# Pool-branch weight product on float16 pairs, staged in the x buffer, with the first-tile weight schedule reordered

A Trainium2 kernel in Tile, reviewed for correctness before it was run.

## The reference

~~~python
import math
import jax, jax.numpy as jnp
from jax import lax
import numpy as np
D_MODEL = 1024
BATCH = 1
SEQ = 4096
DEPTH = 1
D_MIX = D_MODEL
D_ATTN = D_MIX // 2
D_POOL = D_MIX - D_ATTN
HEAD_DIM = 64
N_Q_HEADS = D_ATTN // HEAD_DIM
N_KV_HEADS = 2
Q_PER_KV = N_Q_HEADS // N_KV_HEADS
D_KV = N_KV_HEADS * HEAD_DIM
WINDOW = 128
BLOCK = 128
N_BUCKETS = 32
MAX_DISTANCE = 128
POOL_WINDOWS = (2, 4, 8, 16)
N_POOL_GROUPS = len(POOL_WINDOWS)
POOL_GROUP = D_POOL // N_POOL_GROUPS
D_IN = 2 * D_ATTN + 2 * D_KV + 2 * D_POOL
EPS = 1e-6
NEG = -1e30
kernel_name = "hymba_bidir_swa_pool_hybrid"
def rmsnorm(x, g):
    xf = x.astype(jnp.float32)
    y = xf * lax.rsqrt(jnp.mean(xf * xf, axis=-1, keepdims=True) + EPS)
    return (y * g.astype(jnp.float32)).astype(x.dtype)
def t5_bucket(rel):
    nb = N_BUCKETS // 2
    max_exact = nb // 2
    ret = jnp.where(rel > 0, nb, 0)
    n = jnp.abs(rel)
    nf = jnp.maximum(n, 1).astype(jnp.float32)
    large = max_exact + (jnp.log(nf / max_exact) / math.log(MAX_DISTANCE / max_exact)
                         * (nb - max_exact)).astype(jnp.int32)
    large = jnp.minimum(large, nb - 1)
    return ret + jnp.where(n < max_exact, n, large)
def banded_attention(q, k, v, rel_bias, sink):
    B, S = q.shape[0], q.shape[1]
    nb = S // BLOCK
    qb = q.reshape(B, nb, BLOCK, N_KV_HEADS, Q_PER_KV, HEAD_DIM)
    pad = ((0, 0), (BLOCK, BLOCK), (0, 0), (0, 0))
    kp = jnp.pad(k, pad).reshape(B, nb + 2, BLOCK, N_KV_HEADS, HEAD_DIM)
    vp = jnp.pad(v, pad).reshape(B, nb + 2, BLOCK, N_KV_HEADS, HEAD_DIM)
    kw = jnp.concatenate([kp[:, :-2], kp[:, 1:-1], kp[:, 2:]], axis=2)
    vw = jnp.concatenate([vp[:, :-2], vp[:, 1:-1], vp[:, 2:]], axis=2)
    scale = HEAD_DIM ** -0.5
    s = jnp.einsum('bnqkgd,bnskd->bnkgqs', qb, kw).astype(jnp.float32) * scale
    qi = jnp.arange(BLOCK)[:, None]
    kj = jnp.arange(3 * BLOCK)[None, :]
    rel = (kj - BLOCK) - qi
    bias = rel_bias.astype(jnp.float32)[t5_bucket(rel)]
    bias = jnp.transpose(bias, (2, 0, 1)).reshape(N_KV_HEADS, Q_PER_KV, BLOCK, 3 * BLOCK)
    key_pos = jnp.arange(nb)[:, None] * BLOCK - BLOCK + jnp.arange(3 * BLOCK)[None, :]
    valid = (jnp.abs(rel) <= WINDOW)[None] & ((key_pos >= 0) & (key_pos < S))[:, None, :]
    s = jnp.where(valid[None, :, None, None], s + bias[None, None], NEG)
    sk = sink.astype(jnp.float32).reshape(1, 1, N_KV_HEADS, Q_PER_KV, 1, 1)
    m = jnp.maximum(jnp.max(s, axis=-1, keepdims=True), sk)
    p = jnp.exp(s - m)
    p = p / (jnp.sum(p, axis=-1, keepdims=True) + jnp.exp(sk - m))
    o = jnp.einsum('bnkgqs,bnskd->bnqkgd', p.astype(v.dtype), vw)
    return o.reshape(B, S, N_Q_HEADS * HEAD_DIM)
def multiscale_pool(u, pool_w, pool_scale):
    B, S, _ = u.shape
    uf = u.astype(jnp.float32)
    c = jnp.concatenate([jnp.zeros((B, 1, D_POOL), jnp.float32), jnp.cumsum(uf, axis=1)], axis=1)
    t = jnp.arange(S)
    outs = []
    for gi, w in enumerate(POOL_WINDOWS):
        left = w // 2
        right = w - 1 - left
        lo = jnp.maximum(t - left, 0)
        hi = jnp.minimum(t + right + 1, S)
        sl = slice(gi * POOL_GROUP, (gi + 1) * POOL_GROUP)
        cg = c[..., sl]
        mean = (cg[:, hi] - cg[:, lo]) / (hi - lo).astype(jnp.float32)[None, :, None]
        outs.append(mean - uf[..., sl])
    y = jnp.stack(outs, axis=2)
    y = jnp.einsum('bsgc,gcd->bsgd', y, pool_w.astype(jnp.float32)).reshape(B, S, D_POOL)
    return (y * pool_scale.astype(jnp.float32)).astype(u.dtype)
def setup_inputs(seed: int = 0) -> dict:
    key = jax.random.key(seed)
    ks = jax.random.split(key, 10)
    f32 = jnp.float32
    x = jax.random.normal(ks[0], (BATCH, SEQ, D_MODEL), f32)
    pre_norm_g = 1.0 + 0.05 * jax.random.normal(ks[1], (DEPTH, D_MODEL), f32)
    w_in = jax.random.normal(ks[2], (DEPTH, D_MODEL, D_IN), f32) * D_MODEL ** -0.5
    rel_bias = 0.5 * jax.random.normal(ks[3], (N_BUCKETS, N_Q_HEADS), f32)
    attn_sink = 0.5 * jax.random.normal(ks[4], (DEPTH, N_Q_HEADS), f32)
    pool_w = jax.random.normal(ks[5], (DEPTH, N_POOL_GROUPS, POOL_GROUP, POOL_GROUP), f32) * POOL_GROUP ** -0.5
    pool_scale = 1.0 + 0.1 * jax.random.normal(ks[6], (DEPTH, D_POOL), f32)
    w_out = jax.random.normal(ks[7], (DEPTH, D_MIX, D_MODEL), f32) * D_MIX ** -0.5
    post_norm_g = 1.0 + 0.05 * jax.random.normal(ks[8], (DEPTH, D_MODEL), f32)
    return {"x": x, "pre_norm_g": pre_norm_g, "w_in": w_in, "rel_bias": rel_bias,
            "attn_sink": attn_sink, "pool_w": pool_w, "pool_scale": pool_scale,
            "w_out": w_out, "post_norm_g": post_norm_g}
def reference(x, pre_norm_g, w_in, rel_bias, attn_sink, pool_w, pool_scale, w_out, post_norm_g):
    B, S, _ = x.shape
    splits = [D_ATTN, D_ATTN + D_KV, D_ATTN + 2 * D_KV,
              2 * D_ATTN + 2 * D_KV, 2 * D_ATTN + 2 * D_KV + D_POOL]
    for l in range(DEPTH):
        h = rmsnorm(x, pre_norm_g[l])
        proj = jnp.einsum('bsd,de->bse', h, w_in[l])
        q, k, v, g_a, u_p, g_p = jnp.split(proj, splits, axis=-1)
        q = q.reshape(B, S, N_Q_HEADS, HEAD_DIM)
        k = k.reshape(B, S, N_KV_HEADS, HEAD_DIM)
        v = v.reshape(B, S, N_KV_HEADS, HEAD_DIM)
        a = banded_attention(q, k, v, rel_bias, attn_sink[l]) * jax.nn.silu(g_a)
        p = multiscale_pool(u_p, pool_w[l], pool_scale[l]) * jax.nn.silu(g_p)
        mixed = jnp.einsum('bse,ed->bsd', jnp.concatenate([a, p], axis=-1), w_out[l])
        x = x + rmsnorm(mixed, post_norm_g[l])
    return x
_drawn_inputs = setup_inputs
def setup_inputs(seed=0):
    import zlib
    import numpy as np
    out = dict(_drawn_inputs(seed))
    spreads = {}
    factors = {'attn_sink': 8.0}
    for name, (base, spread) in spreads.items():
        noise = np.random.default_rng([zlib.crc32(name.encode()), seed]).standard_normal(out[name].shape)
        drawn = base * np.exp(spread * noise) if base else spread * noise
        out[name] = __import__('jax').numpy.asarray(drawn.astype(out[name].dtype))
    for name, factor in factors.items():
        out[name] = (out[name] * factor).astype(out[name].dtype)
    return out
~~~

## The kernel before

This version passed the check below.

Parts that the change does not touch are left out, as marked.

~~~python
from contextlib import ExitStack
import numpy as np
import concourse.bass as bass
import concourse.tile as tile
from concourse import mybir
from concourse._compat import with_exitstack
F32 = mybir.dt.float32
F16 = mybir.dt.float16
BF16 = mybir.dt.bfloat16
I32 = mybir.dt.int32
AF = mybir.ActivationFunctionType
ALU = mybir.AluOpType
PSUM = bass.MemoryType.PSUM
DRAM = bass.MemoryType.DRAM
P = 128
S = 4096
D = 1024
KT = D // P
T = 512
NM = S // T
NB = S // P
BPM = T // P
NH = 8
PT_BUFS = 3
QH = 64
PN_BUFS = 2
QR = 32
NK = 2 * P + QR
NC = 3 * P + 1
BW = 3 * P + 2
W_BUFS = 6
EPS = 1e-6
NEG = -1e30
NF = 4 * P
FR = 32
A_GP, A_GA, A_U = 0, 4, 8
B_K, B_V, B_Q = 0, 1, 2
SB = 12
O11, O12, O21, O22, OT1, OT2, OT4, OT3 = range(8)
HK = KT // 2
UT = 2 * P
NU = S // UT
H_SCALE = 2.0**9
HALF = 2 * P
X_SQ = 1.0 / (D**0.5 * H_SCALE)
W_SCALE = 2.0**14
QKV_EVAC = 2.0**-13
UP_EVAC = 2.0**-35
GA_SCALE = 2.0**-35
P_SCALE = 2.0**14
@with_exitstack
def hybrid_layer(ctx: ExitStack, tc, io, out):
    nc = tc.nc
    ctx.enter_context(nc.allow_low_precision("float16 pairs that carry a float32"))
    const = ctx.enter_context(tc.tile_pool(name="const", bufs=1))
    comm = ctx.enter_context(tc.tile_pool(name="comm", bufs=2))
    dram = ctx.enter_context(tc.tile_pool(name="dram", bufs=1, space=DRAM))
    gemm = ctx.enter_context(tc.tile_pool(name="gemm", bufs=1, space=PSUM))
    banks = [0]
    def bank(name):
        banks[0] += 1
        return gemm.tile([P, T], F32, name=name, tag=f"acc{banks[0] % 3}")
    g_pre = const.tile([P, KT], F32, name="g_pre")
    nc.sync.dma_start(g_pre, io["g_pre"])
    mhalf = const.tile([P, 1], F32, name="mhalf")
    nc.vector.memset(mhalf, -0.5)
    raw = const.tile([P, W_BUFS, D], F32, name="raw")
    yflat = const.tile([P, NH * BW + D], F32, name="ybig")
    ybig = yflat[:, : 4 * D].rearrange("p (s d) -> p s d", s=4)
    xt = const.tile([P, 3, 2, 2, HK, HALF], F16, name="xt")
    raw16 = raw.rearrange("p s d -> p (s d)").bitcast(F16)
    wa = const.tile([P, 3, 2, 7 * HK, HALF], F16, name="wa")
    wa_rows = wa.rearrange("p q a (s k) c -> p (q a) s (k c)", s=7)
# ... lines 74 to 76 left out
    wq_a = raw16[:, 7 * D : 11 * D].rearrange("p (s a j k c) -> p s a j k c", s=2, a=2, j=2, k=HK)
    kk = [raw.rearrange("p s d -> p (s d)")[:, 22 * UT + UT * i : 23 * UT + UT * i] for i in range(2)]
    bias = yflat[:, : NH * BW].rearrange("p (h k) -> p h k", h=NH)
    gpost = yflat[:, NH * BW :]
    sc = const.tile([P, 18], F32, name="sc")
    isc = const.tile([P, 18], F32, name="isc")
    cg = const.tile([P, 8], F32, name="cg")
    usc = const.tile([P, 4], F32, name="usc")
    cga = const.tile([P, 2], F32, name="cga")
    invc = const.tile([P, NH], F32, name="invc")
    negc = const.tile([P, NH], F32, name="negc")
    nsink = const.tile([P, NH], F32, name="nsink")
    rowsc = const.tile([P, KT], F32, name="rowsc")
    sigma = const.tile([P, 1], F32, name="sigma")
    epss = const.tile([P, 1], F32, name="epss")
    psc = const.tile([P, 4], F32, name="psc")
# ... lines 93 to 106 left out
    FIRST = {
# ... lines 108 to 110 left out
    f_row = dram.tile([NH, 512], F32, name="f_row")
    f_scr = dram.tile([NH, FR + 1, NF], F32, name="f_scr")
    x_scr = dram.tile([NU, P, 2, 2, HK, HALF], F16, name="x_scr")
    rs_scr = dram.tile([NM, T], F32, name="rs_scr")
    yp_scr = dram.tile([NB, P, 4, P], F32, name="yp_scr")
    ga_scr = dram.tile([NB, P, 4, P], F32, name="ga_scr")
    w_scr = dram.tile([8, P, 2, HK, 512], F16, name="w_scr")
    kv_scr = dram.tile([8, P, 2, 512], F16, name="kv_scr")
    wq_scr = dram.tile([8, P, 2, 2, 512], F16, name="wq_scr")
    y_scr = dram.tile([NM, 2, P, 2, 2, HK, HALF], F16, name="y_scr")
    def load_wo(o):
        nc.sync.dma_start(wo[o], w_scr[o].rearrange("p w (h k) c -> p w h k c", h=2))
    def scale_pow(dst, n2, floor, top, op=ALU.add):
        m2 = comm.tile([P, 1], F32, name="m2", tag="m2")
        nc.vector.tensor_reduce(out=m2, in_=n2, axis=mybir.AxisListType.X, op=op)
        m3 = comm.tile([P, 1], F32, name="m3", tag="m3")
        nc.vector.tensor_scalar(
            out=m3, in0=m2, scalar1=floor, scalar2=2.0 / (top * top), op0=ALU.max, op1=ALU.mult
        )
        m4 = comm.tile([P, 1], F32, name="m4", tag="m4")
        nc.vector.tensor_scalar(
            out=m4.bitcast(I32), in0=m3.bitcast(I32), scalar1=24, scalar2=127,
            op0=ALU.logical_shift_right, op1=ALU.bitwise_xor,
        )
        nc.vector.tensor_scalar(
            out=m4.bitcast(I32), in0=m4.bitcast(I32), scalar1=23, scalar2=None,
            op0=ALU.logical_shift_left,
        )
        n = dst.shape[1]
        nc.vector.tensor_scalar(
            out=dst, in0=m4 if n == 1 else m4.to_broadcast([P, n]), scalar1=2.0**63, scalar2=None,
            op0=ALU.mult,
        )
    with ExitStack() as actx:
        pa = actx.enter_context(tc.tile_pool(name="pa", bufs=2))
        pa1 = actx.enter_context(tc.tile_pool(name="pa1", bufs=1))
        psa = actx.enter_context(tc.tile_pool(name="psa", bufs=2, space=PSUM))
        ones16 = pa1.tile([P, P], BF16, name="ones16")
        nc.vector.memset(ones16, 1.0)
        ones32 = pa1.tile([P, P], F32, name="ones32")
        nc.vector.memset(ones32, 1.0)
        cbig = pa1.tile([P, 8, T], F32, name="cbig")
        edge = pa1.tile([P, 4, 16], F32, name="edge")
        pw = pa1.tile([P, 4, P], F32, name="pw")
        wsq = pa1.tile([P, 18], F32, name="wsq")
        osq = pa1.tile([P, KT], F32, name="osq")
        raw_free, c_free = list(range(W_BUFS)), list(range(8))
        def c_get():
            return c_free.pop(0)
        E = mybir.EngineType
        now = [0.0]
        plan = []
        def due(t, fn, *args):
            plan.append((t, len(plan), fn, args))
        x_p, rs_t = {}, {}
        def first_use():
            nc.scalar.activation(pa1.tile([P, 1], F32, name="dummya"), mhalf, AF.Silu)
        def x_load(b):
            nc.sync.dma_start(ybig[:, b], io["x"][b * P : (b + 1) * P, :])
        def x_square(b, eng=None, src=None):
            junk = pa.tile([P, D], BF16, name=f"jk{b}", tag="sq")
            m, i = divmod(b, BPM)
            if i == 0:
                rs_t[m] = pa.tile([P, 2, BPM], F32, name=f"ssq{m}", tag="ssq")
            acc = rs_t[m][:, 0, i : i + 1]
            src = ybig[:, b] if src is None else src
            if eng is None:
                nc.scalar.activation(junk, src, AF.Square, scale=X_SQ, accum_out=acc)
            else:
                eng.tensor_tensor_reduce(
                    out=junk, in0=src, in1=src, scale=X_SQ**2, scalar=0.0,
                    op0=ALU.mult, op1=ALU.add, accum_out=acc,
                )
        def x_scale(m, i, n=1):
# ... lines 185 to 188 left out
            nc.gpsimd.tensor_tensor(
                out=r, in0=s, in1=mhalf if n == 1 else mhalf.to_broadcast([P, n]), op=ALU.pow
            )
        def x_pair(b):
            return (
                cbig[:, 2 * b : 2 * b + 2].rearrange("p a d -> p (a d)").bitcast(F16)
                .rearrange("p (s a d) -> p s a d", s=2, a=2)
            )
        def x_high(b):
            nc.scalar.activation(
                x_pair(b)[:, :, 0], ybig[:, b].rearrange("p (s d) -> p s d", s=2), AF.Copy,
                scale=rs_t[0][:, 1, b : b + 1],
            )
        def x_low(b):
            p = x_pair(b)
            nc.vector.scalar_tensor_tensor(
                out=p[:, :, 1], in0=ybig[:, b].rearrange("p (s d) -> p s d", s=2),
                scalar=rs_t[0][:, 1, b : b + 1], in1=p[:, :, 0], op0=ALU.mult, op1=ALU.subtract,
            )
        def x_turn(b):
            h, i = divmod(b, 2)
            nc.sync.dma_start(
                xt[:, h].rearrange("p s a k t -> p (s a k) t")[:, :, i * P : (i + 1) * P],
                x_pair(b).rearrange("p s a d -> p (s a d)"), transpose=True,
            )
        XB, WB, YB = (2, 1, 0), (0, 2, 1), (1, 0, 2)
# ... lines 215 to 220 left out
        PLACE = {
# ... lines 222 to 224 left out
        def x_nat(b):
            xn_t[b] = pa.tile([P, D], F32, name=f"xn{b}", tag="xn")
            nc.sync.dma_start(xn_t[b], io["x"][b * P : (b + 1) * P, :])
        def x_nat_square(b):
            x_square(b, None, xn_t.pop(b))
        def rs_row(m):
            nc.sync.dma_start(rs_scr[m].rearrange("(b p) -> p b", p=P), rs_t[m][:, 1])
        def rs_spread(m):
            rb_t[m] = pa1.tile([P, T], F32, name=f"rb{m}", tag="rb")
            nc.sync.dma_start(
                rb_t[m], rs_scr[m].rearrange("(o t) -> o t", o=1).to_broadcast([P, T])
            )
        def y_view(i):
            return ybig[:, i].rearrange("p (k t) -> p k t", k=HK)
        def y_load(m, i):
            h, s = divmod(i, 2)
            t0 = m * T + h * HALF
            nc.sync.dma_start(
                y_view(i),
                io["xT"][s * 512 : s * 512 + 512, t0 : t0 + HALF].rearrange(
                    "(k p) t -> p k t", p=P
                ),
            )
        def y_scale(m, i, eng=nc.vector):
            h = i // 2
            r = rb_t[m][:, h * HALF : (h + 1) * HALF].rearrange("p (o t) -> p o t", o=1)
            eng.tensor_tensor(
                out=y_view(i), in0=y_view(i), in1=r.to_broadcast([P, HK, HALF]), op=ALU.mult
            )
        def x_hi(m, name):
            c, w, i = PLACE[name]
            nc.scalar.copy(couple(m, c)[:, w, 0], y_view(i))
        def x_lo(m, name, eng=nc.vector):
            c, w, i = PLACE[name]
            o = couple(m, c)
            eng.tensor_tensor(out=o[:, w, 1], in0=y_view(i), in1=o[:, w, 0], op=ALU.subtract)
        def x_sum(name, eng=nc.vector):
            o, a, b, op = {
                "S1": (Y22, Y21, Y22, ALU.add), "S3": (Y21, Y11, Y21, ALU.subtract),
                "S2": (Y11, Y22, Y11, ALU.subtract), "S4": (Y12, Y12, Y11, ALU.subtract),
            }[name]
            eng.tensor_tensor(out=ybig[:, o], in0=ybig[:, a], in1=ybig[:, b], op=op)
        def x_store(m, h):
            if m and h:
# ... lines 269 to 273 left out
        def cast(m, name, t):
            due(t, x_hi, m, name)
            due(t + 1.2, x_lo, m, name)
        w_t, n2_t, sq_t = {}, {}, {}
        gg = pa.tile([P, KT, P], BF16, name="gg", tag="yt")
        gb = g_pre.rearrange("p (k o) -> p k o", o=1).to_broadcast([P, KT, P])
        def raw_get(key):
            w_t[key] = raw_free.pop(0)
            return raw[:, w_t[key]]
        def raw_of(key):
            if w_t[key] >= W_BUFS:
                i = 2 * (w_t[key] - W_BUFS)
                return cbig[:, i : i + 2].rearrange("p a d -> p (a d)")
            return raw[:, w_t[key]]
        def raw_k(key):
            return raw_of(key).rearrange("p (k c) -> p k c", k=KT)
        raw_wait = []
        def raw_put(key, ready=False):
            if w_t[key] >= W_BUFS:
                i = 2 * (w_t.pop(key) - W_BUFS)
                c_free.extend((i, i + 1))
                return
            raw_free.insert(0 if ready else len(raw_free), w_t.pop(key))
            if raw_wait:
                raw_load(*raw_wait.pop(0))
        def raw_load(key, src):
            if raw_free:
                nc.sync.dma_start(raw_get(key), src)
            else:
                raw_wait.append((key, src))
        def w_load(si, src):
            raw_load(si, src.rearrange("p k c -> p (k c)"))
        def w_load_c(si, i):
            w_t[si] = W_BUFS + i
            nc.sync.dma_start(raw_of(si), io["w_a"][si].rearrange("p k c -> p (k c)"))
        def gain_square():
            nc.vector.tensor_tensor(out=gg, in0=gb, in1=gb, op=ALU.mult)
        def w_fold(si):
            nc.vector.tensor_tensor(out=raw_k(si), in0=raw_k(si), in1=gb, op=ALU.mult)
        def w_fold_act(si, part):
            for k in range(4 * part, 4 * part + 4):
                nc.scalar.activation(
                    raw_k(si)[:, k], raw_k(si)[:, k], AF.Copy, scale=g_pre[:, k : k + 1]
                )
        def u_load(j):
            raw_load(("u", j), io["w_uT"][j])
        def u_prod(j, half):
            wt = raw_of(("u", j))
            pp = psa.tile([P, 4, P], F32, name=f"wup{j}_{half}", tag="wup", bufs=3)
            w_t["up", j, half] = pp
            for k in range(4):
                kk = half * 4 + k
                nc.tensor.matmul(
                    pp[:, k, :], wt[:, kk * P : (kk + 1) * P], pw[:, j], start=True, stop=True
                )
        def u_fold(j, half):
            if half == 0:
                w_t[A_U + j] = w_t.pop(("u", j))
            ks = slice(half * 4, half * 4 + 4)
            nc.vector.tensor_tensor(
                out=raw_k(A_U + j)[:, ks, :], in0=w_t.pop(("up", j, half)), in1=gb[:, ks, :],
                op=ALU.mult,
            )
        def w_square_raw(si):
            t = pa.tile([P, 2, T], F32, name=f"sq{si}", tag="gp", bufs=3)
            sq_t[si] = t.rearrange("p c t -> p (c t)").bitcast(BF16)[:, :D].rearrange(
                "p (k c) -> p k c", k=KT
            )
            nc.scalar.activation(sq_t[si], raw_k(si), AF.Square)
        def w_norm_raw(si, of):
            first = of not in n2_t
            if first:
                n2_t[of] = psa.tile([P, 2, P], F32, name=f"n2_{of}", tag="n2")
            sq = sq_t.pop(si)
            for k in range(KT):
                nc.tensor.matmul(
                    n2_t[of][:, 0 if first else 1], gg[:, k, :], sq[:, k, :],
                    start=(k == 0 and first), stop=(k == KT - 1), skip_group_check=True,
                )
        def w_square(si):
            junk = pa.tile([P, D], BF16, name=f"wj{si}", tag="sq")
            nc.scalar.activation(junk, raw_of(si), AF.Square, accum_out=wsq[:, si : si + 1])
        def norm_prod(name, rhs):
            n2_t[name] = psa.tile([P, KT], F32, name=f"n2_{name}", tag="n2")[:, : rhs.shape[1]]
            nc.tensor.matmul(n2_t[name], ones32, rhs, start=True, stop=True)
        def w_norm(si):
            norm_prod(si, wsq[:, si : si + 1])
        def pair_norm(s1):
            norm_prod(s1, wsq[:, s1 : s1 + 3 : 2])
        def w_scale(si):
            scale_pow(sc[:, si : si + 1], n2_t.pop(si), 1e-20, W_SCALE)
        def pair_scale(s1):
            n2 = n2_t.pop(s1)
            if len(n2.shape) == 3:
                scale_pow(
                    sc[:, s1 : s1 + 3 : 2], n2.rearrange("p a c -> p (a c)"), 1e-20, W_SCALE,
                    ALU.max,
                )
            else:
                scale_pow(sc[:, s1 : s1 + 3 : 2], n2, 1e-20, W_SCALE)
        def w_scaled(si):
            nc.vector.reciprocal(isc[:, si : si + 1], sc[:, si : si + 1])
        def pair_scaled(s1):
            nc.vector.reciprocal(isc[:, s1 : s1 + 3 : 2], sc[:, s1 : s1 + 3 : 2])
        def pair_gate(s1):
            nc.vector.tensor_scalar(
# ... lines 380 to 387 left out
        def gate_scale():
            nc.vector.tensor_reduce(
                out=cga[:, 0:1], in_=sc[:, A_GA : A_GA + 4], axis=mybir.AxisListType.X, op=ALU.min
            )
            nc.vector.reciprocal(cga[:, 1:2], cga[:, 0:1])
            nc.vector.tensor_scalar(
                out=cga[:, 0:1], in0=cga[:, 0:1], scalar1=GA_SCALE, scalar2=None, op0=ALU.mult
# ... lines 395 to 399 left out
        def w_high(si):
            nc.scalar.activation(w_place(si, 0), raw_k(si), AF.Copy, scale=sc[:, si : si + 1])
        def w_low(si):
            nc.vector.scalar_tensor_tensor(
                out=w_place(si, 1), in0=raw_k(si), scalar=sc[:, si : si + 1], in1=w_place(si, 0),
                op0=ALU.mult, op1=ALU.subtract,
            )
        tt_t = {}
        def t_sums(s1, eng=nc.vector):
            r1, r2 = raw_of(s1), raw_of(s1 + 2)
            b11, b21, b12, b22 = r1[:, :512], r1[:, 512:], r2[:, :512], r2[:, 512:]
            tt = tt_t[s1] = c_get(), c_get()
            t1, t2 = cbig[:, tt[0]], cbig[:, tt[1]]
            def minus(o, a, b):
                eng.tensor_tensor(out=o, in0=a, in1=b, op=ALU.subtract)
            minus(t1, b12, b11)
            minus(t2, b22, t1)
# ... lines 417 to 423 left out
        def t_src(s1, i):
            o = raw_of(s1)[:, 512 * i : 512 * i + 512] if i < 2 else cbig[:, tt_t[s1][i - 2]]
            return o.rearrange("p (k c) -> p k c", k=HK)
        def t_high(s1, i):
            nc.scalar.activation(
                t_place(s1, i, 0), t_src(s1, i), AF.Copy, scale=sc[:, s1 : s1 + 1]
            )
        def t_low(s1, i):
            nc.vector.scalar_tensor_tensor(
                out=t_place(s1, i, 1), in0=t_src(s1, i), scalar=sc[:, s1 : s1 + 1],
                in1=t_place(s1, i, 0), op0=ALU.mult, op1=ALU.subtract,
            )
            if i == 1:
# ... lines 437 to 455 left out
        KV = "kv"
# ... lines 457 to 489 left out
        def row_load():
            row_t["b"] = pa1.tile([32, NH], F32, name="rbias")
            nc.sync.dma_start(row_t["b"], io["rel_bias"])
            row_t["o"] = pa.tile([32, 512], F32, name="onehot", tag="yt")
            nc.sync.dma_start(row_t["o"], io["onehot"])
        def row_prod():
            row_t["p"] = psa.tile([NH, 512], F32, name="fp", tag="wup", bufs=3)
            nc.tensor.matmul(row_t["p"], row_t["b"], row_t["o"], start=True, stop=True)
        def row_keep():
            row_t["s"] = pa.tile([NH, 512], F32, name="fs", tag="yt")
# ... lines 500 to 507 left out
        def small_loads():
            row_t["sk"] = pa1.tile([P, NH], F32, name="sk")
# ... lines 510 to 513 left out
            row_t["m"] = pa1.tile([P, 3 * P], F32, name="mask")
# ... lines 515 to 579 left out
        def out_square(k):
            junk = pa.tile([P, D], BF16, name=f"oj{k}", tag="sq")
# ... lines 582 to 597 left out
        wo_t, wt_t = {}, {}
        def wo_load(kk):
            raw_load(("w", kk), io["w_out"][kk])
        def wo_scale(kk):
            w = raw_of(("w", kk))
            nc.scalar.activation(w, w, AF.Copy, scale=rowsc[:, kk : kk + 1])
# ... lines 604 to 645 left out
        def u_tile(m, n):
            if (m, n) not in u_t:
                u_t[m, n] = pa.tile([P, 2, T + 16], F32, name=f"u{m}_{n}", tag="u", bufs=3)
            return u_t[m, n]
        def g_tile(m, n):
            if (m, n) not in g_t:
                g_t[m, n] = pa.tile([P, 2, T], F32, name=f"gp{m}_{n}", tag="gp", bufs=3)
            return g_t[m, n]
        def ga_tile(*key):
            if key not in s_t:
                s_t[key] = pa.tile(
# ... lines 657 to 687 left out
        def pool_tile(m, j):
# ... lines 689 to 692 left out
            for lv in range(j + 1):
                n -= 1 << lv
                nxt = pa.tile([P, T + 16], F32, name=f"ws{m}_{j}_{lv}", tag="ws")
# ... lines 696 to 710 left out
            if m == NM - 1 and j > 1:
                t = pa.tile([P, D], F32, name=f"yt{m}_{j}", tag="xn")[:, :T]
            else:
                t = pa.tile([P, T], F32, name=f"yt{m}_{j}", tag="yt")
# ... lines 715 to 740 left out
        def warm_up():
            junk = psa.tile([P, 512], F32, name="warm", tag="wup", bufs=3)
# ... lines 743 to 789 left out
        QU, QP, QG = 2, 0, 1
        STEPS = (
# ... lines 792 to 795 left out
        def product(m, op, q):
            name, slot, what = STEPS[op]
            if what == "p1":
                acc_t[m, q, "a"] = gemm.tile([P, 2, HALF], F32, name=f"ch{m}_{q}", tag=f"acc{q}")
            elif what == "c11":
                acc_t[m, q, "b"] = psa.tile(
                    [P, 2, HALF], F32, name=f"pb{m}_{q}", tag="wup", bufs=3
                )
            elif what == "c22":
                acc_t[m, q, "a"] = gemm.tile([P, 2, HALF], F32, name=f"cl{m}_{q}", tag=f"acc{q}")
# ... lines 806 to 852 left out
        def plain_ga(m, n, h):
            ga_bank[n, h] = acc = (
                psa.tile([P, 2, HALF], F32, name=f"pg{n}{h}", tag="wup", bufs=3) if n
                else gemm.tile([P, 2, HALF], F32, name=f"pg{n}{h}", tag=f"acc{QG}")
            )
            i = 0
            for w in range(2):
                x = couple(m, "XW"[h])[:, w]
                for k in range(HK):
                    for wi, xi in ((0, 0), (1, 0), (0, 1)):
                        for c in range(2):
                            nc.tensor.matmul(
                                acc[:, c],
                                wa[:, QG, wi, (2 * n + w) * HK + k, c * P : (c + 1) * P],
                                x[:, xi, k, :], start=(i == 0), stop=(i > 3 * 2 * KT - 3),
                                skip_group_check=True,
                            )
                            i += 1
        def plain_gates(m, n, h):
            silus(m, QG, n, h, ga_bank[n, h])
        def ga_store(m, n, h):
            s = s_t.pop((m, n, h))
            b0 = m * BPM + 2 * h
            for b in range(2):
# ... lines 877 to 909 left out
        SLOT = 5.2
        PT = 2.62
        OP = 3 * PT
        MACRO = 7 * OP
        for t, b in ((0.0, 0), (0.1, 1), (0.3, 2), (0.4, 3)):
            due(t, x_load, b)
        for t, si in ((0.2, 0), (0.25, 2), (9.5, 1), (10.8, 3)):
            due(t, w_load, si, io["w_a"][si])
        due(20.7, lambda: nc.sync.dma_start(pw, io["pool_w"].rearrange("j p c -> p j c")))
        due(20.8, u_load, 0)
        due(20.9, u_load, 2)
        for b, (s, c, h, l) in enumerate(
            ((4.7, 5.95, 7.05, 8.15), (5.95, 7.1, 8.15, 9.4), (11.4, 12.5, 15.0, 16.4),
             (12.5, 13.6, 17.3, 18.0))
# ... lines 924 to 933 left out
        ):
            due(s, w_square_raw, si)
            due(n, w_norm_raw, si, 0)
            due(f, w_fold, si)
            due(h, w_high, si)
            due(l, w_low, si)
# ... lines 940 to 957 left out
        due(21.5, c_free_all)
        def pair_split(s1, t):
            due(t, pair_norm, s1)
            due(t + 0.4, pair_scale, s1)
            due(t + 1.1, pair_scaled, s1)
            for i, si in enumerate((s1, s1 + 2)):
                due(t + 1.4 + 1.2 * i, w_high, si)
                due(t + 2.6 + 1.3 * i, w_low, si)
            if s1 < A_U:
                due(t + 5.3, pair_gate, s1)
        def t_first(s1, t):
            due(t, t_sums, s1)
            for i in (0, 1):
                due(t + 2.8 + 0.7 * i, t_high, s1, i)
                due(t + 3.5 + 0.7 * i, t_low, s1, i)
        def t_last(s1, t):
            for i in (3, 2):
                due(t + 0.7 * (3 - i), t_high, s1, i)
                due(t + 0.7 + 0.7 * (3 - i), t_low, s1, i)
        def both(j, t, d=1.9):
            for i in range(2):
                for half in range(2):
                    due(t + d * i, u_prod, j + 2 * i, half)
                    due(t + 1.1 + 0.9 * half + d * i, u_fold, j + 2 * i, half)
        def tile0(si, t):
            due(t, mm, si)
            after0(si, t + SLOT)
            return t + SLOT
        due(20.9, w_fold, 1)
        due(22.2, w_square, 1)
        due(22.2, w_fold, 3)
        due(23.5, w_square, 3)
        pair_split(1, 25.0)
        for half in range(2):
            due(27.1, u_prod, 0, half)
            due(30.5 + 0.7 * half, u_fold, 0, half)
        t = tile0(1, 29.3)
        t_first(0, 31.9)
        due(32.0, w_square, 8)
        for half in range(2):
            due(t, u_prod, 2, half)
            due(t + 1.9 + 0.7 * half, u_fold, 2, half)
        due(34.7, u_load, 1)
        due(36.4, u_load, 3)
        due(38.0, w_square, 10)
        t = tile0(3, t + 1.9)
        t_last(0, 38.0)
        due(37.9, w_fold, 4)
        due(t + 1.3, w_square, 4)
        due(t + 4.4, w_fold, 6)
        due(t + 5.7, w_square, 6)
        pair_split(8, t)
        both(1, t + 0.4)
        due(t + 4.2, w_square, 9)
        due(t + 6.1, w_square, 11)
        t = tile0(8, t + 4.2)
        t_first(1, t - 1.5)
        due(28.0, w_load_c, 4, 2)
        due(29.0, w_load_c, 6, 3)
        pair_split(9, t - 0.1)
        t = tile0(10, t)
        t_last(1, t + 1.5)
        t = tile0(9, t)
        t_first(8, t - 1.5)
        due(t + 2.5, w_fold, 5)
        due(t + 3.8, w_square, 5)
        due(t - 1.0, w_load, 5, io["w_a"][5])
        due(t + 3.0, w_load, 7, io["w_a"][7])
        pair_split(4, t - 0.1)
        t = tile0(11, t)
        t_last(8, t + 4.0)
        due(t + 0.5, w_fold, 7)
        due(t + 1.8, w_square, 7)
        t = tile0(4, t)
        pair_split(5, t - 0.1)
        t = tile0(6, t)
        t_first(9, t + 5.5)
        t_last(9, t + 10.0)
        t = tile0(5, t)
        t1 = t = tile0(7, t)
        due(t1 - 45.0, edge_load)
        due(t1 - 10.0, x_store, 0, 0)
        due(t1 - 9.0, x_store, 0, 1)
        def x_loads(m, *ts):
            for i, (a, b) in enumerate(ts):
                due(a, x_nat, m * BPM + i)
                due(b, x_nat_square, m * BPM + i)
            due(ts[-1][1] + 1.3, x_scale, m, 0, BPM)
            due(ts[-1][1] + 3.3, rs_row, m)
        x_loads(1, (27.0, 33.0), (28.0, 35.0), (36.0, 42.0), (37.0, 44.0))
        due(t1 - 16.0, rs_spread, 1)
        for i in range(4):
            due(t1 - 26.0 + 0.2 * i, y_load, 1, i)
            due(t1 - 10.5 + 1.3 * i, y_scale, 1, i)
# ... lines 1052 to 1056 left out
        due(t1 + 6.0, x_store, 1, 1)
        for i, name in enumerate(("S1", "S3", "S2", "S4")):
            due(t1 + 4.0 + 1.25 * i, x_sum, name)
        cast(1, "S2", t1 + 9.0)
# ... lines 1061 to 1063 left out
        for i, n, h in ((0, 0, 0), (1, 1, 0), (2, 0, 1), (3, 1, 1)):
            due(t1 + 5.24 * i, plain_ga, 1, n, h)
            due(t1 + 5.24 * i + 5.4, plain_gates, 1, n, h)
            due(t1 + 5.24 * i + 6.9, ga_store, 1, n, h)
        t_first(4, t1 + 14.3)
        t_last(4, t1 + 18.5)
        t_first(5, t1 + 19.5)
        t_last(5, t1 + 24.0)
        def macro_x(m, t, op, s21, s4, s3, ys):
            cast(m, "S4", s4)
# ... lines 1074 to 1090 left out
            due(op(6) + 6.0, x_store, m + 1, 1)
            for i, name in enumerate(("S1", "S3", "S2", "S4")):
                due(T0[m + 1] - (0.8 if m == 1 else 2.86) + 1.25 * i, x_sum, name)
        def x_ahead(m, t, spread=50.0):
# ... lines 1095 to 1100 left out
        def kv_level():
            k, v = SB + B_K, SB + B_V
            lev = n2_t["lev"] = comm.tile([P, 1], F32, name="lev", tag="lev")
# ... lines 1104 to 1106 left out
        def kv_even():
            w = raw_of(SB + B_V)
            nc.scalar.activation(w, w, AF.Copy, scale=n2_t.pop("lev"))
        def kv_pair():
            k, v = SB + B_K, SB + B_V
            at_(1, 15.0, w_load, v, io["w_b"][B_V])
            at_(1, 27.0, w_fold_act, v, 0)
            at_(1, 29.6, w_fold_act, v, 1)
            at_(5, 2.0, w_load, k, io["w_b"][B_K])
            at_(5, 29.0, w_load, v, io["w_b"][B_V])
            for t, si, part in ((9.5, k, 0), (12.1, k, 1), (35.6, v, 0), (38.2, v, 1)):
                at_(5, t, w_fold_act, si, part)
            for si, m, t, n in ((v, 1, 37.9, 39.5), (k, 5, 20.0, 23.4)):
                at_(m, t, w_square, si)
                at_(m, n, w_norm, si)
                at_(m, n + 0.5, w_scale, si)
# ... lines 1123 to 1126 left out
            at_(6, 2.0, q_sums, KV)
            for g, (mm, h) in enumerate(((5, 43.3), (5, 49.3), (6, 5.4), (6, 8.0))):
                at_(mm, h, q_high, KV, g)
                at_(mm, h + 1.2, q_low, KV, g)
                at_(mm, h + 3.2, q_store, KV, g)
        def wo_rows(k, m, scale, s1, s2, *highs):
            at_(m, -10.0, wo_load, k)
            at_(m, -9.9, wo_load, HK + k)
            at_(m, scale, wo_scale, k)
            at_(m, scale + 1.1, wo_scale, HK + k)
            at_(m, s1, wo_sum1, k)
            for o, h in zip((O11, O21, OT1, OT4), highs):
# ... lines 1139 to 1144 left out
        def q_pair(c, m, d, sums, *parts):
            s1, s2 = Q1 + c, Q1 + c + 2
            at_(m, d - 9.0, w_load, s1, io["w_b"][B_Q + c])
            at_(m, d - 8.9, w_load, s2, io["w_b"][B_Q + c + 2])
            for t, si, part in ((3.4, s1, 0), (6.0, s1, 1), (8.6, s2, 0), (11.2, s2, 1)):
                at_(m, d + t, w_fold_act, si, part)
            at_(m, d + 15.0, w_square, s1)
            at_(m, d + 17.0, w_square, s2)
            at_(m, d + 23.0, pair_norm, s1)
            at_(m, d + 23.5, pair_scale, s1)
            at_(m, d + 24.2, pair_scaled, s1)
            at_(*sums, q_sums, c)
            for g, (mm, h) in enumerate(parts):
                at_(mm, h, q_high, c, g)
                at_(mm, h + 1.2, q_low, c, g)
# ... lines 1160 to 1223 left out
    pb = ctx.enter_context(tc.tile_pool(name="pb", bufs=2, reuse_waits="tile"))
    pb1 = ctx.enter_context(tc.tile_pool(name="pb1", bufs=1, reuse_waits="tile"))
    ps_s = ctx.enter_context(tc.tile_pool(name="ps_s", bufs=1, space=PSUM, reuse_waits="tile"))
    ps_o = ctx.enter_context(tc.tile_pool(name="ps_o", bufs=1, space=PSUM, reuse_waits="tile"))
    RK = 3 * UT
    k_all = pb1.tile([P, 2, RK + UT], F16, name="k_all")
    wq_b.append(pb1.tile([P, 2, 2, HK, P], F16, name="wq_c"))
    p_all = pb1.tile([P, 4, BW], F32, name="p_all")
# ... lines 1232 to 1236 left out
    QUADS = ("A11", "A12", "S2", "S1", "S4", "S3", "A22")
# ... lines 1238 to 1294 left out
    s_bank = [ps_s.tile([P, 2, 512], F32, name=f"s{i}") for i in range(2)]
# ... lines 1296 to 1325 left out
    def logits(b, half, i):
        nk, lo, j0 = columns(b), keys(b)[0] * P, 2 * half
        if i == 0:
            nm_t[b, half] = pb.tile([P, 4], F32, name=f"nm{b}_{half}", tag="nm")
            den_t[b, half] = pb.tile([P, 4], F32, name=f"den{b}_{half}", tag="den")
            rd_t[b, half] = pb.tile([P, 2, 4], F32, name=f"rd{b}_{half}", tag="rd")
# ... lines 1332 to 1374 left out
    def probs(b, half, i):
        nk = len(keys(b)) * P
        if i == ORDER[0]:
            pn_t[b, half] = pb.tile(
# ... lines 1379 to 1400 left out
    ORDER = (0, 2, 1, 3)
# ... lines 1402 to 1496 left out
    def proj_k(u, i):
        kv_t[u] = gemm.tile([P, 2, UT], F32, name=f"kv{u}", tag=f"acc{i}")
# ... lines 1499 to 1524 left out
    def v_tile(u):
        v_t[u] = pb.tile([P, 2, 2, P], F16, name=f"vv{u}", tag="v", bufs=3)
# ... lines 1527 to 1532 left out
    KV_STEPS = {
# ... lines 1534 to 1537 left out
    def kv_product(m, what, bank, onto=None):
        name, slot = KV_STEPS[what]
        if onto is None:
            kv_t[m, "kv", what] = (
                ps_o.tile([P, UT], F32, name=f"k{what}_{m}", tag="o") if bank == "o"
                else gemm.tile([P, UT], F32, name=f"k{what}_{m}", tag=f"acc{bank}")
# ... lines 1544 to 1578 left out
    def high_v(u, m, src):
        v = vt_t[u] = pb.tile([P, 2, UT], F16, name=f"vt{u}", tag="vt", bufs=1)
# ... lines 1581 to 1592 left out
    def q_acc(key, bank):
        kv_t[key] = gemm.tile([P, 2, UT], F32, name="aq" + "_".join(map(str, key)), tag=f"acc{bank}")
# ... lines 1595 to 1610 left out
    def q_tile(u, half):
        q_t[u, half] = pb.tile([P, 2, 2, UT], F16, name=f"q{u}_{half}", tag=f"q{half}", bufs=1)
# ... lines 1613 to 1628 left out
    def q_keep(m):
        kq[m, 1] = pb.tile([P, 2, UT], F32, name=f"kq1_{m}", tag="kq1", bufs=1)
        nc.scalar.mul(kq[m, 1], kv_t[m, "p1"], QKV_EVAC)
    def q_join(m, what, i, o):
        if o == 2 and what == "p5":
            kq[m, 2] = pb.tile([P, 2, UT], F32, name=f"kq2_{m}", tag="kq2", bufs=1)
# ... lines 1635 to 1647 left out
    def values_cut(b, bank):
        o_ps = ps_o.tile([P, 4, P], F32, name=f"o{b}", tag="o")
        p_ps = gemm.tile([P, 512], F32, name=f"ob{b}", tag=f"acc{bank}")
# ... lines 1651 to 1678 left out
    def values(b, bank=None):
# ... lines 1680 to 1683 left out
        o_ps = o_t[b] = ps_o.tile([P, 4, P], F32, name=f"o{b}", tag="o")
# ... lines 1685 to 1703 left out
    def gate_side(b, side):
        if side:
            at[b] = pb.tile([P, 4, P], F32, name=f"at{b}", tag="at")
# ... lines 1707 to 1712 left out
    def gate(b):
        if isinstance(o_t[b], tuple):
            return gate_side(b, 0)
        at[b] = pb.tile([P, 4, P], F32, name=f"at{b}", tag="at")
# ... lines 1717 to 1722 left out
    def high(u, name, f):
        if u:
            tag = {"12": "s1"}.get(name, name)
            y = pb.tile([P, 4, 2, P], F16, name=f"y{name}_{u}", tag=f"y{tag}", bufs=1)
# ... lines 1727 to 1747 left out
    def pool_in(u, i):
        yf[u, i] = pb.tile([P, 4, P], F32, name=f"yf{i}_{u}", tag=f"yf{i}", bufs=1)
        nc.sync.dma_start(yf[u, i], yp_scr[rb(2 * u + i)])
    def sum1(u):
        yf[u, 2] = pb.tile([P, 4, P], F32, name=f"s1_{u}", tag="s1", bufs=1)
# ... lines 1753 to 1768 left out
    LO, HI = slice(0, 512), slice(512, D)
    last_z = {}
    def last_product(i, name, o, c, first):
        if first:
            n = {(1, 0): 0, (1, 1): 2, (0, 0): 1}.get((i, c))
            last_z[i, c] = (
                gemm.tile([P, 512], F32, name=f"z{i}{c}", tag=f"acc{n}") if n is not None
# ... lines 1776 to 1792 left out
    def last_square(i, c):
        junk = pb.tile([P, 512], BF16, name=f"jkz{i}{c}", tag="junk", bufs=1)
# ... lines 1795 to 1798 left out
    def product(u, name, o, tag, acc=None):
        y = y_t.pop((u, name))
        if acc is None:
            z_t[u, tag] = gemm.tile([P, 512], F32, name=f"m{name}_{u}", tag=f"acc{tag}")
# ... lines 1803 to 1811 left out
    def open_unit(u):
        if u > 1:
            mo_t[u] = [pb.tile([P, D], F32, name=f"mo{u}_0", tag="mo0", bufs=2)]
# ... lines 1815 to 1818 left out
        ss_t[u] = pb.tile([P, 4], F32, name=f"ss{u}", tag="ss")
# ... lines 1820 to 1822 left out
    def open_second(u):
        mo_t[u].append(pb.tile([P, D], F32, name=f"mo{u}_1", tag="mo1", bufs=1))
    def square(u, i, c, bank=None):
        junk = pb.tile([P, 512], BF16, name=f"jkb{u}_{i}{c}", tag="junk", bufs=1)
# ... lines 1827 to 1845 left out
    def mean(u, i):
        ss = ss_t[u]
        ms = pb.tile([P, 1], F32, name=f"ms{u}_{i}", tag="ms")
# ... lines 1849 to 1852 left out
        rs_t[u, i] = pb.tile([P, 1], F32, name=f"rs{u}_{i}", tag="rs")
# ... lines 1854 to 1872 left out
    dummy = pb1.tile([P, 1], F32, name="dummy")
# ... lines 1874 to 1904 left out
    M, MK = 2.6, 1.3
# ... lines 1906 to 2115 left out
    V, G = nc.vector, nc.gpsimd
# ... lines 2117 to 2234 left out
    E = mybir.EngineType
# ... lines 2236 to 2256 left out
def kernel(x, pre_norm_g, w_in, rel_bias, attn_sink, pool_w, pool_scale, w_out, post_norm_g):
# ... lines 2258 to 2286 left out
    io = {
        n: nc.dram_tensor(f"in_{n}", a.shape, mybir.dt.from_np(a.dtype), kind="ExternalInput").ap()
        for n, a in arrays.items()
    }
    out = nc.dram_tensor("out_0", (S, D), F32, kind="ExternalOutput").ap()
# ... lines 2292 to 2296 left out
~~~

## The change

The product of the `u` input weights with `pool_w` moves from float32 matmuls to three float16 matmuls on high/low pairs, with power-of-two scales taken from sums of squares and undone in the gain fold. The raw `w_uT` blocks and their pairs live in the four `ybig` rows, idle between the first x tile and the next `y_load`, so a raw weight slot is taken only when the folded block is written. The first tile's order is rearranged around this, with column block 4 moved ahead of the pool blocks, so TensorE has work while pairs are prepared.

~~~diff
--- before.py
+++ after.py
@@ -151,8 +151,11 @@
         nc.vector.memset(ones32, 1.0)
         cbig = pa1.tile([P, 8, T], F32, name="cbig")
         edge = pa1.tile([P, 4, 16], F32, name="edge")
         pw = pa1.tile([P, 4, P], F32, name="pw")
+        pw16 = pa1.tile([P, 4, 2, P], F16, name="pw16")
+        usq = pa1.tile([P, 6], F32, name="usq")
+        up = pa1.tile([P, 2, 5], F32, name="up")
         wsq = pa1.tile([P, 18], F32, name="wsq")
         osq = pa1.tile([P, KT], F32, name="osq")
         raw_free, c_free = list(range(W_BUFS)), list(range(8))
         def c_get():
@@ -315,25 +318,84 @@
                 nc.scalar.activation(
                     raw_k(si)[:, k], raw_k(si)[:, k], AF.Copy, scale=g_pre[:, k : k + 1]
                 )
         def u_load(j):
-            raw_load(("u", j), io["w_uT"][j])
+            nc.sync.dma_start(ybig[:, j // 2], io["w_uT"][j])
+        def pw_square(c):
+            junk = pa.tile([P, D], BF16, name=f"pj{c}", tag="sq")[:, : 2 * P]
+            nc.scalar.activation(
+                junk.rearrange("p (j c) -> p j c", j=2), pw[:, c::2], AF.Square,
+                accum_out=usq[:, 3 * c + 2 : 3 * c + 3],
+            )
+        def u_square(j):
+            junk = pa.tile([P, D], BF16, name=f"uj{j}", tag="sq")
+            i = 3 * (j % 2) + j // 2
+            nc.scalar.activation(
+                junk, ybig[:, j // 2], AF.Square, accum_out=usq[:, i : i + 1]
+            )
+        def u_norm(c):
+            norm_prod(("u", c), usq[:, 3 * c : 3 * c + 3])
+        def u_scale(c):
+            s, back = up[:, c, :3], up[:, c, 3:]
+            nc.vector.tensor_scalar(
+                out=s, in0=n2_t.pop(("u", c)), scalar1=1e-20, scalar2=2.0 / (W_SCALE * W_SCALE),
+                op0=ALU.max, op1=ALU.mult,
+            )
+            nc.vector.tensor_scalar(
+                out=s.bitcast(I32), in0=s.bitcast(I32), scalar1=24, scalar2=127,
+                op0=ALU.logical_shift_right, op1=ALU.bitwise_xor,
+            )
+            nc.vector.tensor_scalar(
+                out=s.bitcast(I32), in0=s.bitcast(I32), scalar1=23, scalar2=None,
+                op0=ALU.logical_shift_left,
+            )
+            nc.vector.tensor_scalar(
+                out=s, in0=s, scalar1=2.0**63, scalar2=None, op0=ALU.mult
+            )
+        def u_back(c):
+            s, back = up[:, c, :3], up[:, c, 3:]
+            nc.vector.tensor_tensor(
+                out=back, in0=s[:, :2], in1=s[:, 2:3].to_broadcast([P, 2]), op=ALU.mult
+            )
+            nc.vector.reciprocal(back, back)
+        def pw_high(c):
+            nc.scalar.activation(pw16[:, c::2, 0], pw[:, c::2], AF.Copy, scale=up[:, c, 2:3])
+        def pw_low(c):
+            nc.vector.scalar_tensor_tensor(
+                out=pw16[:, c::2, 1], in0=pw[:, c::2], scalar=up[:, c, 2:3],
+                in1=pw16[:, c::2, 0], op0=ALU.mult, op1=ALU.subtract,
+            )
+        def u_pair(j):
+            return ybig[:, 2 + j // 2].bitcast(F16).rearrange("p (a d) -> p a d", a=2)
+        def u_high(j):
+            i = j // 2
+            nc.scalar.activation(
+                u_pair(j)[:, 0], ybig[:, j // 2], AF.Copy, scale=up[:, j % 2, i : i + 1]
+            )
+        def u_low(j):
+            i = j // 2
+            nc.vector.scalar_tensor_tensor(
+                out=u_pair(j)[:, 1], in0=ybig[:, j // 2], scalar=up[:, j % 2, i : i + 1],
+                in1=u_pair(j)[:, 0], op0=ALU.mult, op1=ALU.subtract,
+            )
         def u_prod(j, half):
-            wt = raw_of(("u", j))
             pp = psa.tile([P, 4, P], F32, name=f"wup{j}_{half}", tag="wup", bufs=3)
             w_t["up", j, half] = pp
             for k in range(4):
-                kk = half * 4 + k
-                nc.tensor.matmul(
-                    pp[:, k, :], wt[:, kk * P : (kk + 1) * P], pw[:, j], start=True, stop=True
-                )
+                d = (half * 4 + k) * P
+                for n, (a, b) in enumerate(((0, 0), (0, 1), (1, 0))):
+                    nc.tensor.matmul(
+                        pp[:, k, :], u_pair(j)[:, a, d : d + P], pw16[:, j, b],
+                        start=(n == 0), stop=(n == 2),
+                    )
         def u_fold(j, half):
             if half == 0:
-                w_t[A_U + j] = w_t.pop(("u", j))
+                raw_get(A_U + j)
             ks = slice(half * 4, half * 4 + 4)
-            nc.vector.tensor_tensor(
-                out=raw_k(A_U + j)[:, ks, :], in0=w_t.pop(("up", j, half)), in1=gb[:, ks, :],
-                op=ALU.mult,
+            i = 3 + j // 2
+            nc.vector.scalar_tensor_tensor(
+                out=raw_k(A_U + j)[:, ks, :], in0=w_t.pop(("up", j, half)),
+                scalar=up[:, j % 2, i : i + 1], in1=gb[:, ks, :], op0=ALU.mult, op1=ALU.mult,
             )
         def w_square_raw(si):
             t = pa.tile([P, 2, T], F32, name=f"sq{si}", tag="gp", bufs=3)
             sq_t[si] = t.rearrange("p c t -> p (c t)").bitcast(BF16)[:, :D].rearrange(
@@ -987,54 +1049,69 @@
         due(22.2, w_square, 1)
         due(22.2, w_fold, 3)
         due(23.5, w_square, 3)
         pair_split(1, 25.0)
-        for half in range(2):
-            due(27.1, u_prod, 0, half)
-            due(30.5 + 0.7 * half, u_fold, 0, half)
-        t = tile0(1, 29.3)
-        t_first(0, 31.9)
-        due(32.0, w_square, 8)
-        for half in range(2):
-            due(t, u_prod, 2, half)
-            due(t + 1.9 + 0.7 * half, u_fold, 2, half)
-        due(34.7, u_load, 1)
-        due(36.4, u_load, 3)
-        due(38.0, w_square, 10)
-        t = tile0(3, t + 1.9)
-        t_last(0, 38.0)
-        due(37.9, w_fold, 4)
-        due(t + 1.3, w_square, 4)
-        due(t + 4.4, w_fold, 6)
-        due(t + 5.7, w_square, 6)
-        pair_split(8, t)
-        both(1, t + 0.4)
-        due(t + 4.2, w_square, 9)
-        due(t + 6.1, w_square, 11)
-        t = tile0(8, t + 4.2)
-        t_first(1, t - 1.5)
+        def u_split(c, s, h):
+            for j, d in ((c, 0.0), (c + 2, 1.2)):
+                due(s + d, u_square, j)
+                due(h + 0.5 + d, u_high, j)
+                due(h + 1.6 + d, u_low, j)
+            due(s + 2.4, u_norm, c)
+            due(s + 2.5, u_scale, c)
+            due(h, pw_high, c)
+            due(h + 0.5, pw_low, c)
+            due(h + 3.2, u_back, c)
+        for c in range(2):
+            due(27.1 + 0.5 * c, pw_square, c)
+        u_split(0, 27.6, 30.4)
+        u_split(1, 38.5, 42.0)
+        due(34.0, u_load, 1)
+        due(35.2, u_load, 3)
+        t = tile0(1, 28.3)
+        for j in (0, 2):
+            for half in range(2):
+                due(t + 0.2 * j, u_prod, j, half)
+                due(t + 1.5 + 0.7 * half + 0.7 * j, u_fold, j, half)
+        t_first(0, 37.0)
+        t = tile0(3, t + 2.8)
+        due(32.0, w_fold, 4)
+        due(33.3, w_square, 4)
+        due(34.5, w_fold, 6)
+        due(35.8, w_square, 6)
         due(28.0, w_load_c, 4, 2)
         due(29.0, w_load_c, 6, 3)
+        pair_split(4, t - 5.0)
+        due(40.5, w_square, 8)
+        due(41.7, w_square, 10)
+        t = tile0(4, t)
+        for j in (1, 3):
+            for half in range(2):
+                due(t + 0.2 * j, u_prod, j, half)
+                due(t + 0.8 + 0.7 * half + 0.7 * j, u_fold, j, half)
+        pair_split(8, t - 3.5)
+        t = tile0(8, t + 2.8)
+        due(t - 4.2, w_square, 9)
+        due(t - 2.6, w_square, 11)
+        t_last(0, t - 5.0)
+        t_first(1, t - 1.5)
         pair_split(9, t - 0.1)
         t = tile0(10, t)
         t_last(1, t + 1.5)
+        due(t - 1.0, w_load, 5, io["w_a"][5])
+        due(t + 3.0, w_load, 7, io["w_a"][7])
         t = tile0(9, t)
         t_first(8, t - 1.5)
         due(t + 2.5, w_fold, 5)
         due(t + 3.8, w_square, 5)
-        due(t - 1.0, w_load, 5, io["w_a"][5])
-        due(t + 3.0, w_load, 7, io["w_a"][7])
-        pair_split(4, t - 0.1)
         t = tile0(11, t)
-        t_last(8, t + 4.0)
-        due(t + 0.5, w_fold, 7)
-        due(t + 1.8, w_square, 7)
-        t = tile0(4, t)
-        pair_split(5, t - 0.1)
+        due(t - 1.0, w_fold, 7)
+        due(t + 0.3, w_square, 7)
+        pair_split(5, t + 0.6)
         t = tile0(6, t)
+        t_last(8, t + 0.5)
         t_first(9, t + 5.5)
         t_last(9, t + 10.0)
-        t = tile0(5, t)
+        t = tile0(5, t + 1.2)
         t1 = t = tile0(7, t)
         due(t1 - 45.0, edge_load)
         due(t1 - 10.0, x_store, 0, 0)
         due(t1 - 9.0, x_store, 0, 1)
~~~

## The check

The check is the build for the chip, then a run in the instruction-level simulator with its race detector on. The run must end, and the outputs must be finite and agree with the reference within bounds. The ways it can end:

A. it passes
B. a data race: two accesses to the same memory (SBUF, PSUM or DRAM) that nothing orders, a PSUM bank conflict among them
C. a semaphore race: a wait that different increments can meet, or an increment or clear that is not ordered with a wait and can change what the wait sees
D. deadlock or hang: instructions wait on each other for ever, whether the build finds the cycle, the simulator stops, or the run times out
E. NaN or inf turns up in an output or on the way
F. wrong values: finite, but they differ from the reference by more than the check allows
G. a read of memory that was never written or still holds another tile's data, or an access out of bounds
H. the build refuses the kernel: no space, an operand or instruction that the hardware rules do not allow, or a check of the builder such as low-precision accumulation
I. the chip stops the program with an error

## The review, before the run

`plan` is keyed by `due` time, so the emission order was worked out with real times. Tile derives the waits from that order.

**`ybig` reuse.** The last visible x times end at 18.0 (`x_low`). `u_load` 0 and 2 follow at 20.8 and 20.9 into rows 0 and 1.
- `u_low(0)` and `u_low(2)` fall at 32.0 and 33.2, before `u_load` 1 and 3 overwrite those rows at 34.0 and 35.2.
- Pairs 0 and 2 (rows 2 and 3) are read by `u_prod` at 33.5 and 33.9. `u_high` 1 and 3 rewrite them at 42.5 and 43.7.
- The second products are at 46.9 and 47.3. `y_load(1, i)` starts at t1 - 26 = 61.1, with t1 = 87.1.

All accesses are views of one tile, and a float16 bitcast is already used in `x_pair`. `bias` and `gpost` share these bytes, but later `y_load`s would destroy them if they were written this early.

**Producer before consumer.**
- Set 0: `pw_square` 27.1, `u_square` 27.6 and 28.8, `u_norm` 30.0, `u_scale` 30.1, `pw_high` 30.4, `pw_low` 30.9, `u_back` 33.6, first `u_fold` 35.0.
- Set 1: `u_norm` 40.9, `u_scale` 41.0, `u_low` 43.6 and 44.8, `u_back` 45.2, `u_fold` 48.2.

All six `usq` columns are written before they are read. `up` columns 3 and 4 are written before the fold reads them.

**Raw slots.** `raw_get` has no waiting path, so an empty list would fail at build.
- Blocks 0, 2, 1, 3 hold slots 0 to 3. Blocks 8 and 10 take 4 and 5 at 35.0 and 36.4.
- `t_sums(0)` is at 37.0 and `t_low(0, 1)` at 41.2, which should return both slots of pair 0. The release lines are partly unseen, but the old `u_load` times fit this.
- Blocks 9 and 11 then take them at 48.2 and 49.6. Blocks 5 and 7 load at 58.9 and 62.9, after pair 1 is released (53.2 to 57.4).

For `cbig`, `t_last(0)` ends at 51.1 before `t_sums(1)` at 53.2. Pair 8 starts at 63.6, after pair 1 ends at 62.8.

**Weights before products.** `w_low` against `mm`: 4 at 39.1/41.5, 8 at 45.8/49.5, 10 at 47.1/54.7, 9 at 57.2/59.9, 11 at 58.5/65.1, 5 at 73.5/76.7, 7 at 74.8/81.9. Transformed operands come after both plain products of their pair. `pair_gate(4)` at 41.8 precedes `after0(4)` at 46.7.

**PSUM.** Four `wup` tiles are requested before the first fold, with three buffers. The fourth waits only for `u_fold(0, 0)`, which needs only the first product, and folds run in product order, so there is no cycle. The `n2` tiles are consumed in write order. Each `pp[:, k, :]` group runs start to stop before the next opens in that bank. The PSUM page of the Trainium skill says a later start clears bits, not data, so finished blocks survive.

**Numerics.** The bit trick matches `scale_pow` per column and bounds the Frobenius norm by 2^14, so float16 cannot overflow. Typical elements are tens, so the low half keeps useful bits. The dropped low×low term is near 2^-22. `up[:, c, 3:]` is the reciprocal of a product of powers of two and undoes both scales.

**Shapes.** `pw[:, c::2]` and `pw16[:, c::2, 0]` are both [P, 2, P]. `pw_square` is the only visible `accum_out` over two free dimensions. It should sum both.

**Least trust: SBUF space.** `pw16`, `usq` and `up` add about 2.1 KiB per partition. `raw`, `yflat`, `xt` and `wa` take 151,616 bytes. The visible `pa` tags take about 45.6 KB and `pa1` about 23 KB, so the old kernel was near 221 KB plus the unseen `ga_tile`. With two 2 KiB `ga` buffers the new total is about 227.6 KB of 229,376. With three it would overflow. The string `n2_('u', 0)`, made from a tuple key, is a smaller build risk.

Chances: A 76, B 2, C 1, D 3, E 1, F 4, G 2, H 10, I 1.

Forecast: A

## The result

The version passed the check.

## An earlier try

An earlier version of this change deadlocked:

~~~text
DeadlockException: Deadlock detected!
Tile wup2_1_534 (needed by I-535, InstMatmult from kernel.py::386) is waiting for a slot of tag 'wup' of pool 'psa' (bufs=3); all of that tag's slots are held by wup0_0_495, wup0_1_508, wup2_0_521.
If the tiles on a line above must be live at the same time, raise bufs= for their tag or give some of them another tag.
  line 2369, in kernel: with tile.TileContext(nc, schedule_with_timeline_sim=True) as tc:
~~~

From that version to this one:

~~~diff
--- before.py
+++ after.py
@@ -1056,20 +1056,20 @@
                 due(h + 0.5 + d, u_high, j)
                 due(h + 1.6 + d, u_low, j)
             due(s + 2.4, u_norm, c)
             due(s + 2.5, u_scale, c)
             due(h, pw_high, c)
             due(h + 0.5, pw_low, c)
             due(h + 3.2, u_back, c)
         for c in range(2):
             due(27.1 + 0.5 * c, pw_square, c)
-        u_split(0, 28.2, 31.5)
-        u_split(1, 39.0, 43.0)
+        u_split(0, 27.6, 30.4)
+        u_split(1, 38.5, 42.0)
         due(34.0, u_load, 1)
         due(35.2, u_load, 3)
         t = tile0(1, 28.3)
         for j in (0, 2):
             for half in range(2):
                 due(t + 0.2 * j, u_prod, j, half)
                 due(t + 1.5 + 0.7 * half + 0.7 * j, u_fold, j, half)
         t_first(0, 37.0)
         t = tile0(3, t + 2.8)
@@ -1081,42 +1081,42 @@
         due(29.0, w_load_c, 6, 3)
         pair_split(4, t - 5.0)
         due(40.5, w_square, 8)
         due(41.7, w_square, 10)
         t = tile0(4, t)
         for j in (1, 3):
             for half in range(2):
                 due(t + 0.2 * j, u_prod, j, half)
                 due(t + 0.8 + 0.7 * half + 0.7 * j, u_fold, j, half)
-        t = tile0(6, t + 2.8)
-        pair_split(8, t - 5.0)
-        t = tile0(8, t)
+        pair_split(8, t - 3.5)
+        t = tile0(8, t + 2.8)
         due(t - 4.2, w_square, 9)
         due(t - 2.6, w_square, 11)
         t_last(0, t - 5.0)
         t_first(1, t - 1.5)
         pair_split(9, t - 0.1)
         t = tile0(10, t)
         t_last(1, t + 1.5)
+        due(t - 1.0, w_load, 5, io["w_a"][5])
+        due(t + 3.0, w_load, 7, io["w_a"][7])
         t = tile0(9, t)
         t_first(8, t - 1.5)
         due(t + 2.5, w_fold, 5)
         due(t + 3.8, w_square, 5)
-        due(t - 1.0, w_load, 5, io["w_a"][5])
-        due(t + 3.0, w_load, 7, io["w_a"][7])
         t = tile0(11, t)
-        t_last(8, t + 4.0)
-        due(t + 0.5, w_fold, 7)
-        due(t + 1.8, w_square, 7)
-        pair_split(5, t + 3.0)
+        due(t - 1.0, w_fold, 7)
+        due(t + 0.3, w_square, 7)
+        pair_split(5, t + 0.6)
+        t = tile0(6, t)
+        t_last(8, t + 0.5)
         t_first(9, t + 5.5)
         t_last(9, t + 10.0)
-        t = tile0(5, t)
+        t = tile0(5, t + 1.2)
         t1 = t = tile0(7, t)
         due(t1 - 45.0, edge_load)
         due(t1 - 10.0, x_store, 0, 0)
         due(t1 - 9.0, x_store, 0, 1)
         def x_loads(m, *ts):
             for i, (a, b) in enumerate(ts):
                 due(a, x_nat, m * BPM + i)
                 due(b, x_nat_square, m * BPM + i)
             due(ts[-1][1] + 1.3, x_scale, m, 0, BPM)
~~~

## Why

The times below assume that `plan` is emitted in order of its `due` times; the loop that emits it is among the lines left out.

**The `wup` slots decide.** Four `wup` tiles come before the first fold in that order, and the tag has three buffers. In both versions the order is `u_prod(0, 0)` and `u_prod(0, 1)` at 33.5, then `u_prod(2, 0)` and `u_prod(2, 1)` at 33.9. The folds follow at 35.0, 35.7, 36.4 and 37.1. The fourth tile therefore needs `u_fold(0, 0)` to run before it can be written.

In the earlier try, `u_split(0, 28.2, 31.5)` put `u_low(2)` at 31.5 + 1.6 + 1.2 = 34.3. The code order was then: the holders `wup0_0`, `wup0_1` and `wup2_0`, the waiter `wup2_1`, `u_low(2)`, `u_fold(0, 0)`. The low half of pair 2 was written after the products that read it. Its write had to wait for those reads, and half of them sat behind the missing slot. `u_fold(0, 0)`, which frees the first slot, comes after `u_low(2)` on VectorE. If VectorE keeps that order, the cycle closes: the waiter needs the fold, the fold is behind `u_low(2)`, and `u_low(2)` needs the waiter's matmuls.

`u_split(0, 27.6, 30.4)` moves `u_low(2)` to 33.2, which is 0.7 before its products. In the printed lines VectorE then has nothing ahead of the first fold that depends on the fourth tile. Every other changed call in the diff from the earlier try falls after 37.1 in code order, so this call is the one that counts.

The same slip would also have been a numerical fault: the products would have read old x data as the low half of row 3. This was not run, because the build stopped first.

**Set 1 has more room.** `u_low(3)` is at 42.0 + 1.6 + 1.2 = 44.8, and its products are at 47.3. Even the earlier 43.0 gave 45.8.

**Rows of `ybig`.** Rows 0 and 1 are read last for set 0 by `u_low` at 32.0 and 33.2, and reloaded at 34.0 and 35.2. Rows 2 and 3 are read by the products at 33.5 and 33.9, and rewritten by `u_high` at 42.5 and 43.7. A `u_load(1)` placed before `u_low(0)` would have fed the next block into the low half of block 0.

**Raw slots.** `raw_get(A_U + j)` pops without waiting. Blocks 8 and 10 take the two slots that blocks 0, 2, 1 and 3 leave. Blocks 9 and 11, at 48.2 and 49.6, need two more to be returned; `t_low(0, 1)` at 41.2 fits, though the release is in lines left out. An empty list would have stopped the build.

**Numbers.** Scale and inverse are powers of two, and `u_back` precedes the folds (33.6 against 35.0, 45.2 against 48.2). Each column group runs from `start=(n == 0)` to `stop=(n == 2)` before the next begins.

**Not settled.** The tool message names waiter and holders, but not what kept `u_fold(0, 0)` from running. So the VectorE link is inferred. The pass also gives no accuracy margin and no figure for free SBUF.

## On a chip

No run on a chip is shown. The four sequential groups in one `wup` bank rest on the Trainium skill's PSUM page, by which a new start clears bits and leaves finished data; whether the reordered schedule is faster on a chip, and how close the float16-pair result comes to the bounds there, is open.

## The review in hindsight

The forecast was right. The steps that carried it were real times for the `due` calls it checked, and the count of four `wup` tiles against three buffers.

One closing argument was too short: "The fourth waits only for `u_fold(0, 0)`, which needs only the first product, and folds run in product order, so there is no cycle." The fold also needs `u_back(0)` at 33.6, and it shares VectorE with `u_low`. The same sentence could have been written about the earlier try, which deadlocked on exactly these four tiles.

What makes the argument hold is `u_low(2)` at 33.2 against `u_prod(2, ...)` at 33.9. The review had both numbers, but compared `u_low(2)` only with the `u_load` that follows it. Its producer list for set 0 goes from `pw_low` to `u_back` without `u_high` or `u_low`, while the list for set 1 includes `u_low`.

SBUF space, named as the place of least trust, proved sufficient. What the earlier try had wrong was the order of set 0's last low half and its products, now 0.7 apart.

## What to carry to other kernels

When a schedule is a list of times, check each producer against its own consumer, not only against the next overwrite. A producer listed after its reader becomes a write that waits for the read, and the reader sees old data.

Where more tiles of a tag are written before the first release than it has buffers, list what each engine holds in code order between the first write that lacks a buffer and that release. The earlier try stopped on a fourth tile with three buffers, and moving the preparation of its operand ahead of the products went with the version that passes.
